# A change to a kernel

A Trainium2 kernel in raw Bass. Each change is traced through the code before it is run; then its result is given, and at the end why.

## The inputs

From the reference program:

~~~python
D_MODEL = 1024
BATCH = 1
SEQ = 512
DEPTH = 2
CHUNK = 64
N_MIXERS = 2
N_LAYERS_A = (DEPTH + 1) // 2
N_LAYERS_B = DEPTH // 2
EPS = 1e-6
DN_HEADS = 8
DN_DK = 128
DN_DV = 128
DN_CONV = 4
DN_QK = DN_HEADS * DN_DK
DN_V = DN_HEADS * DN_DV
DN_CONV_DIM = 2 * DN_QK + DN_V
DN_IN = DN_CONV_DIM + DN_V + 2 * DN_HEADS
SW_HEADS = 16
SW_KV_HEADS = 4
SW_HEAD_DIM = 64
SW_GROUPS = SW_HEADS // SW_KV_HEADS
SW_WINDOW = 128
SW_WINDOW_CHUNKS = SW_WINDOW // CHUNK
SW_IN = (SW_HEADS + 2 * SW_KV_HEADS) * SW_HEAD_DIM
ROPE_THETA = 10000.0
D_FF = 4 * D_MODEL
PLE_DIM = 256
kernel_name = "hybrid_deltanet_swa_sink_encoder"
_drawn_inputs = setup_inputs
def setup_inputs(seed: int = 0) -> dict:
    key = jax.random.key(seed)
    ks = jax.random.split(key, 24)
    f32 = jnp.float32
    nrm = lambda k, shape, scale: jax.random.normal(k, shape, f32) * scale
    return {
        "x": nrm(ks[0], (BATCH, SEQ, D_MODEL), 1.0),
        "p": nrm(ks[1], (DEPTH, BATCH, SEQ, PLE_DIM), 1.0),
        "positions": jax.random.randint(ks[2], (BATCH, 1), 0, 4096, jnp.int32)
                     + jnp.arange(SEQ, dtype=jnp.int32)[None, :],
        "norm_mix": 1.0 + nrm(ks[3], (DEPTH, D_MODEL), 0.02),
        "norm_mlp": 1.0 + nrm(ks[4], (DEPTH, D_MODEL), 0.02),
        "norm_ple": 1.0 + nrm(ks[5], (DEPTH, D_MODEL), 0.02),
        "norm_final": 1.0 + nrm(ks[6], (D_MODEL,), 0.02),
        "dn_w_in": nrm(ks[7], (N_LAYERS_A, D_MODEL, DN_IN), D_MODEL ** -0.5),
        "dn_conv_w": nrm(ks[8], (N_LAYERS_A, DN_CONV, DN_CONV_DIM), DN_CONV ** -0.5),
        "dn_a_log": jnp.log(jax.random.uniform(ks[9], (N_LAYERS_A, DN_HEADS), f32, 1.0, 16.0)),
        "dn_dt_bias": 1.0 + nrm(ks[10], (N_LAYERS_A, DN_HEADS), 0.1),
        "dn_norm_w": 1.0 + nrm(ks[11], (N_LAYERS_A, DN_DV), 0.02),
        "dn_w_out": nrm(ks[12], (N_LAYERS_A, DN_V, D_MODEL), DN_V ** -0.5),
        "sw_w_in": nrm(ks[13], (N_LAYERS_B, D_MODEL, SW_IN), D_MODEL ** -0.5),
        "sw_b_in": nrm(ks[14], (N_LAYERS_B, SW_IN), 0.02),
        "sw_sinks": nrm(ks[15], (N_LAYERS_B, SW_HEADS), 0.5),
        "sw_w_out": nrm(ks[16], (N_LAYERS_B, SW_HEADS * SW_HEAD_DIM, D_MODEL), (SW_HEADS * SW_HEAD_DIM) ** -0.5),
        "sw_b_out": nrm(ks[17], (N_LAYERS_B, D_MODEL), 0.02),
        "mlp_w_up": nrm(ks[18], (DEPTH, D_MODEL, D_FF), D_MODEL ** -0.5),
        "mlp_w_down": nrm(ks[19], (DEPTH, D_FF, D_MODEL), D_FF ** -0.5),
        "ple_w_proj": nrm(ks[20], (DEPTH, PLE_DIM, D_MODEL), PLE_DIM ** -0.5),
        "ple_w_gate": nrm(ks[21], (DEPTH, D_MODEL, D_MODEL), D_MODEL ** -0.5),
    }
def setup_inputs(seed=0):
    import zlib
    import numpy as np
    out = dict(_drawn_inputs(seed))
    spreads = {}
    factors = {'norm_mix': 3.163,
     'norm_mlp': 2.704,
     'norm_ple': 64.0,
     'norm_final': 7.349,
     'dn_dt_bias': 43.844,
     'dn_norm_w': 5.718,
     'sw_b_in': 13.629,
     'sw_sinks': 64.0,
     'sw_b_out': 39.712,
     'dn_a_log': 5.94}
    for name, (base, spread) in spreads.items():
        noise = np.random.default_rng([zlib.crc32(name.encode()), seed]).standard_normal(out[name].shape)
        drawn = base * np.exp(spread * noise) if base else spread * noise
        out[name] = __import__('jax').numpy.asarray(drawn.astype(out[name].dtype))
    for name, factor in factors.items():
        out[name] = (out[name] * factor).astype(out[name].dtype)
    return out
~~~

## The kernel

This version passes the check below. Parts that the changes do not touch are left out, as marked.

~~~python
import math
from contextlib import ExitStack
import numpy as np
import concourse.bass as bass
from concourse import mybir
F32 = mybir.dt.float32
F32R = mybir.dt.float32r
I32 = mybir.dt.int32
ALU = mybir.AluOpType
ACT = mybir.ActivationFunctionType
AX = mybir.AxisListType.X
P = 128
D = 1024
S = 512
KT = D // P
NT = S // P
CH = 64
# ... lines 18 to 21 left out
EARLY = HEADS_A - 2
HD = 64
KVH = 4
GRP = 4
HALF = HD // 2
# ... lines 27 to 32 left out
SCALE = HD ** -0.5
TWO_PI = (6.28125, 0.0019350051879882812, 3.019916050561733e-07)
def hybrid_trunk(nc, x, p, positions, norm_mix, norm_mlp, norm_ple, norm_final,
# ... lines 36 to 39 left out
    with ctx:
        def sb(name, shape, dt=F32):
            return ctx.enter_context(nc.sbuf_tensor(name, shape, dt))
        def sem(name):
            return ctx.enter_context(nc.semaphore(name))
        hT = sb("hT", [P, KT, S])
        aH, aL = sb("aH", [P, KT, S], F32R), sb("aL", [P, KT, S], F32R)
        bH, bL = sb("bH", [P, KT, S], F32R), sb("bL", [P, KT, S], F32R)
        wRaw = sb("wRaw", [P, 2, PW])
        wH, wL = sb("wH", [P, 2, PW], F32R), sb("wL", [P, 2, PW], F32R)
        psum = ctx.enter_context(nc.psum_tensor("psum", [P, 8, S], F32))
        bank = [psum[:, i, :] for i in range(8)]
        ropeC, ropeS = sb("ropeC", [P, S]), sb("ropeS", [P, S])
        ident = sb("ident", [P, P])
        ones = sb("ones", [P, P])
        rBC = sb("rBC", [P, S])
# ... lines 56 to 58 left out
        sqT = sb("sqT", [P, 2, S])
        sqSum = sb("sqSum", [P, S])
# ... lines 61 to 65 left out
        tile_done = sem("tile_done")
# ... lines 67 to 72 left out
        def load_square(sp, n, view):
            s = n % 2
            dst = wRaw[:, s, :].rearrange("p (k n) -> p k n", k=KT)
            for q in range(2):
                sp.dma_start(dst[:, 4 * q:4 * q + 4, :], view[:, 4 * q:4 * q + 4, :]).then_inc(panel_in[s], PANEL_INC // 2)
# ... lines 78 to 89 left out
        def panel_parts(w, slot, n, split):
# ... lines 91 to 93 left out
            if not (isinstance(n, int) and N_SW <= n <= N_SW + GRP):
                return [v]
            order = "p (k f g c) -> p k f g c" if split else "p (k g f c) -> p k f g c"
            v = v.rearrange(order, k=KT, f=2, g=KVH)
            return [v[:, :, f] for f in range(2)]
        def prep_hi(act, n, slot, extra=0):
# ... lines 100 to 104 left out
            last = [nc.scalar.copy(o, r) for o, r in zip(panel_parts(wH, slot, n, True), panel_parts(wRaw, slot, n, False))][-1]
            last.then_inc(panel_hi, 1)
        def prep_lo(dve, n, slot, half=None):
            if isinstance(n, int) and n >= N_END:
                return
            dve.wait_ge(panel_hi, n + 1)
            last = [nc.vector.tensor_tensor(o, r, h_.bitcast(F32), ALU.subtract)
                    for o, r, h_ in zip(*([v if half is None else v[:, half * v.shape[1] // 2:(half + 1) * v.shape[1] // 2]
                                           for v in panel_parts(w, slot, n, w is not wRaw)] for w in (wL, wRaw, wH)))][-1]
            if half != 0:
                last.then_inc(panel_lo, 1)
# ... lines 116 to 122 left out
        R_BK = R_BQ + 2 * GRP
        colsA, colsB = sb("colsA", [P, R_NORMW + 1]), sb("colsB", [P, R_BK + 2])
        sinks = sb("sinks", [P, KVH, GRP])
        vBias = sb("vBias", [P, KVH * HD])
# ... lines 127 to 130 left out
        work = sbd("work", [P, 10, S])
# ... lines 132 to 161 left out
        def consts_sp(sp):
# ... lines 163 to 176 left out
            for j in range(GRP):
                for f in range(2):
                    src = sw_b_in[0, 0:D].rearrange("(g j f i) -> j f g i", g=KVH, j=GRP, f=2)[j:j + 1, f]
                    sp.dma_start(rowsB[R_BQ + 2 * j + f:R_BQ + 2 * j + f + 1, :].rearrange("o (g i) -> o g i", g=KVH), src).then_inc(late_in, 16)
            for f in range(2):
                src = sw_b_in[0, D:D + KVH * HD].rearrange("(o g f i) -> o f g i", o=1, g=KVH, f=2)[:, f]
                sp.dma_start(rowsB[R_BK + f:R_BK + f + 1, :].rearrange("o (g i) -> o g i", g=KVH), src).then_inc(late_in, 16)
            sp.dma_start(sinks[:].rearrange("p g j -> p (g j)"), sw_sinks[0:1, :].to_broadcast([P, KVH * GRP])).then_inc(late_in, 16)
            sp.dma_start(vBias[:], sw_b_in[0:1, D + KVH * HD:].to_broadcast([P, KVH * HD])).then_inc(late_in, 16)
        N_CONST = 16 * (7 + 1 + 3)
        N_LATE = 16 * (2 + 2 * GRP + 2 + 2)
        posI = sbd("posI", [P, NT], I32)
        posF = sbd("posF", [P, NT])
        freq = sbd("freq", [P, HALF])
        ang = sbd("ang", [P, 2, NT, HALF])
        turn = sbd("turn", [P, 2, NT, HALF])
# ... lines 193 to 197 left out
        rope_ok = sem("rope_ok")
        def rope_dve(dve):
# ... lines 200 to 204 left out
            for s_ in range(2):
                v.tensor_tensor(ang[:, s_], posF[:].unsqueeze(2).to_broadcast([P, NT, HALF]),
                                freq[:].unsqueeze(1).to_broadcast([P, NT, HALF]), ALU.mult)
# ... lines 208 to 214 left out
            v.tensor_scalar(turn[:], turn[:], big, None, ALU.subtract)
            dve.drain()
            for part in TWO_PI:
                v.scalar_tensor_tensor(out=ang[:], in0=turn[:], scalar=-part, in1=ang[:], op0=ALU.mult, op1=ALU.add)
# ... lines 219 to 222 left out
        def rope_act(act):
            act.wait_ge(ang_ok, 1)
            for g in range(KVH):
                last = nc.scalar.activation(trig[:, :, :, g * HALF:(g + 1) * HALF], ang[:], ACT.Sin)
            last.then_inc(trig_ok, 1)
        def rope_act2(act):
            act.wait_ge(trig_done, 1)
            nc.scalar.copy(ropeC[:], bank[6])
            nc.scalar.copy(ropeS[:], bank[7]).then_inc(rope_ok, 1)
# ... lines 232 to 238 left out
        def consts_pool(pool):
# ... lines 240 to 252 left out
            for i in range(HALF):
                g.memset(freq[:, i:i + 1], float(np.float32(THETA) ** (-np.float32(2 * i) / np.float32(HD))))
# ... lines 255 to 265 left out
            keep(v, 0, [[-2, CH], [0, 2]], 1)
            keep(v, 0, [[2, CH], [0, 2]], -1)
            keep(v, -1, [[0, CH], [1, 2]], 0)
# ... lines 269 to 313 left out
        def first_tr_act(act):
            act.wait_ge(cols_done, 1)
            nc.scalar.copy(colsA[:], bank[4][:, 0:R_NORMW + 1]).then_inc(cols_ok, 1)
            act.drain()
            for k in range(KT):
                act.wait_ge(x_tr, KT + k + 1)
                nc.scalar.activation(aH[:, k, :], bank[XB[k % 4]], ACT.Copy, scale=gains[:, 0, k:k + 1]).then_inc(x_hi, 1)
# ... lines 321 to 324 left out
        def first_tr_dve(dve):
            dve.wait_ge(cols_ok, 1)
            for k in range(KT):
                dve.wait_ge(x_hi, k + 1)
                nc.vector.scalar_tensor_tensor(out=aL[:, k, :], in0=bank[XB[k % 4]], scalar=gains[:, 0, k:k + 1],
                                               in1=aH[:, k, :].bitcast(F32), op0=ALU.mult, op1=ALU.subtract).then_inc(x_lo, 1)
# ... lines 331 to 344 left out
        def gates_act(act):
            act.wait_ge(const_in, N_CONST)
            nc.scalar.copy(gwH[:], gw[:]).then_inc(gw_hi, 1)
        def gates_act2(act):
            act.wait_ge(gateT_done, 1)
            nc.scalar.copy(kHatT[0:GATE_COLS, :], bank[4][0:GATE_COLS, :]).then_inc(gateT_ok, 1)
            prep_hi(act, 1, 1)
            act.wait_ge(cols_done, 2)
            nc.scalar.copy(colsB[:], bank[7][:, 0:R_BK + 2]).then_inc(cols_ok, 1)
# ... lines 354 to 364 left out
        def gates_dve(dve):
            v = nc.vector
            dve.wait_ge(gw_hi, 1)
            v.tensor_tensor(gwL[:], gw[:], gwH[:].bitcast(F32), ALU.subtract).then_inc(gw_lo, 1)
# ... lines 369 to 399 left out
        def gates_pe(pe):
            pe.wait_ge(gw_lo, 1)
            pe.wait_ge(x_lo, KT)
            for k in range(KT):
                last = product(bank[4][0:GATE_COLS, :], gwH[:, k, :], gwL[:, k, :], aH[:, k, :], aL[:, k, :], k == 0, k == KT - 1)
            last.then_inc(gateT_done, 1)
        def gates_pe2(pe):
            pe.wait_ge(rope_ok, 1)
# ... lines 408 to 427 left out
        inv, decM = t4(xScaled[:, 1, 0:S]), t4(xScaled[:, 1, S:])
        invT, tMask = t4(xScaled[:, 2, 0:S]), t4(xScaled[:, 2, S:])
        solT = [t4(xScaled[:, 3, i * S:(i + 1) * S]) for i in range(2)]
        taps = sbd("taps", [P, CONV, S])
        kDec = [trig[:, i] for i in range(2)]
        vSc = sbd("vSc", [P, 2, NT, P])
        kHatT = sbd("kHatT", [P, S])
# ... lines 435 to 437 left out
        yF = sbd("yF", [P, S])
# ... lines 439 to 446 left out
        NL = len(LEVELS)
# ... lines 448 to 498 left out
        def load_dn(sp, h, j):
            for i in range(2):
                dst = wRaw[:, j, i * D:(i + 1) * D].rearrange("p (k n) -> p k n", k=KT)
                sp.dma_start(dst, dn_in_v[:, :, bass.ds(h * P + (2 * j + i) * D, P)]).then_inc(panel_in[j], PANEL_INC // 2)
# ... lines 503 to 507 left out
        def dn_out_sp(sp):
            for m in range(4):
                n = N_DNOUT + m
                sp.wait_ge(panel_lo, n - 1)
                dst = wRaw[:, n % 2, 0:EARLY * 256].rearrange("p (k n) -> p k n", k=EARLY)
                v = dn_w_out[0][0:EARLY * P, 256 * m:256 * m + 256].rearrange("(k p) n -> p k n", p=P)
                for q in range(2):
                    ks = slice(q * EARLY // 2, (q + 1) * EARLY // 2)
                    sp.dma_start(dst[:, ks, :], v[:, ks, :]).then_inc(panel_in[n % 2], PANEL_INC // 2)
# ... lines 517 to 525 left out
        def project_pe(pe, h, u0, u1, first=False):
            for u in range(u0, u1):
# ... lines 528 to 536 left out
                last = product(bank[b % 2], wH[:, b // 2, c:c + P], wL[:, b // 2, c:c + P],
                               aH[:, k, :], aL[:, k, :], k == 0, k == KT - 1)
                if k == KT - 1:
                    last.then_inc(tile_done, 1)
        def out_early_pe(pe, u0, u1):
            for u in range(u0, u1):
                m, k = u // EARLY, u % EARLY
                n = N_DNOUT + m // 2
                if k == 0:
# ... lines 546 to 549 left out
                    elif m == 1:
# ... lines 551 to 562 left out
        def taps_act(act, h, b, first=False):
# ... lines 564 to 566 left out
            for c in range(CONV):
                last = nc.scalar.activation(taps[:, c, c:S], bank[b % 2][:, 0:S - c], ACT.Copy,
# ... lines 569 to 582 left out
        def silu_dve(dve, h, b, s, reused):
            dve.wait_ge(tanh_ok, 4 * h + (1, 2, 4)[b])
            if reused:
                if b == 0:
                    dve.wait_ge(ws_done, 3 * h - 3)
                elif b == 2:
# ... lines 589 to 612 left out
        def dn_step_pe(pe, b, a, p, s, out0=None):
            done = [0 if out0 is None else out0]
            def fill(n):
# ... lines 616 to 618 left out
                elif out0 is not None:
# ... lines 620 to 759 left out
        def dn_step_act(act, b, a, p, s, n):
# ... lines 761 to 766 left out
            def tail(part):
                if b is None:
                    return
                if part == 0:
                    act.wait_ge(o_ok, 4 * b + 4)
                    c_.activation(oSq, oTok[:], ACT.Square).then_inc(osq_ok, 1)
                else:
                    act.wait_ge(y_ok, b + 1)
                    c_.copy(bH[:, b, :], yF[:]).then_inc(yh_ok, 1)
            def inverse(i):
                act.wait_ge(xtr_done, (NL + 1) * a + i + 1)
                dst = inv if i == 0 else solT[1 - s] if i == NL else invT
                c_.copy(dst, t4(bank[BZ])).then_inc(xtr_ok, 1)
# ... lines 780 to 814 left out
        def dn_step_dve(dve, b, a, p, s, n, reused):
            v = nc.vector
            tt, stt = v.tensor_tensor, v.scalar_tensor_tensor
# ... lines 818 to 829 left out
            def advance(n):
# ... lines 831 to 842 left out
                else:
                    dve.wait_ge(oq_ok, 3 * b + n)
                    tt(oTok[:, n, :], oTok[:, n, :], bank[BO][:, P:2 * P], ALU.add).then_inc(o_ok, 1)
            def tail(part):
                if b is None:
                    return
                if part == 0:
                    tt(os4[:, 1, :], rq[:, s, :], rq[:, s, :], ALU.mult)
# ... lines 851 to 853 left out
                    tt(os4[:, 0, :], os4[:, 0, :], os4[:, 1, :], ALU.mult)
                    dve.drain()
                    v.tensor_scalar(os4[:, 0, :], os4[:, 0, :], 1.0 / (P * P), EPS, ALU.mult, ALU.add).then_inc(os_ok, 1)
                elif part == 1:
# ... lines 858 to 861 left out
                    tt(oTok[:], oTok[:], bc(os4[:, 3, :]), ALU.mult).then_inc(on_ok, 1)
                elif part == 2:
                    dve.wait_ge(otr_done, b + 1)
                    stt(out=yF[:], in0=bank[BS], scalar=normW, in1=zF[s], op0=ALU.mult, op1=ALU.mult).then_inc(y_ok, 1)
                else:
                    dve.wait_ge(yh_ok, b + 1)
                    tt(bL[:, b, :], yF[:], bH[:, b, :].bitcast(F32), ALU.subtract).then_inc(yl_ok, 1)
            def masked(i):
                dve.wait_ge(t_done, NL * a + i + 1)
                tt(tMask, t4(bank[BY]), bm(maskLev[:, i, :]), ALU.mult).then_inc(t_ok, 1)
            def grown(i):
                dve.wait_ge(p_done, NL * a + i + 1)
                tt(inv, inv, t4(bank[BX]), ALU.subtract).then_inc(x_ok, 1)
            if a is None:
# ... lines 876 to 884 left out
                prep_lo(dve, n, n % 2)
# ... lines 886 to 898 left out
            tt(cK[:, a_, :], kc[:, 0, :], hc[:, a_, B_, :], ALU.mult).then_inc(c_ok, 1)
# ... lines 900 to 902 left out
            prep_lo(dve, n, 1, 0)
            dve.wait_ge(decC_ok, a + 1)
            dve.wait_ge(kk_done, a + 1)
            tt(lowT, t4(bank[BZ]), decC, ALU.mult)
            residual(1)
            dve.drain()
            tt(invT, lowT, bm(maskPair[:]), ALU.mult)
            solved(1)
            dve.drain()
            tt(invT, bm(ident[:]), invT, ALU.subtract).then_inc(x1_ok, 1)
            advance(1)
            dve.wait_ge(ktr_done, a + 1)
            tt(kDec[a_], t4(bank[BY]), bc(hc[:, a_, ED_, :]), ALU.mult).then_inc(kd_ok, 1)
            residual(2)
            prep_lo(dve, n, 1, 1)
# ... lines 918 to 922 left out
            tt(attT[a_], t4(bank[BX]), decM, ALU.mult).then_inc(att_ok, 1)
# ... lines 924 to 934 left out
            for i in range(1, NL):
                masked(i)
                if p is not None:
                    if i == 1:
                        silu_dve(dve, p, 0, s, reused)
                    elif i == 4:
                        silu_dve(dve, p, 1, s, reused)
                elif i in (2, 4):
# ... lines 943 to 946 left out
                if i == VTR:
                    dve.wait_ge(vtr_done, a + 1)
                    dve.wait_ge(vs_ok, a + 1)
                    tt(vSc[:, a_], t4(bank[BZ]), bc(kc[:, 1, :]), ALU.mult).then_inc(vs_tok, 1)
# ... lines 951 to 954 left out
                if i in (2, 3):
                    prep_lo(dve, n + 1, 0, i - 2)
            tail(3)
            if p is None:
                out_early_dve(dve, 4)
                prep_lo(dve, n + 2, 1)
# ... lines 961 to 1008 left out
        def dn_dve(dve):
            for b in range(2):
                silu_dve(dve, 0, b, 0, False)
            prep_lo(dve, 2, 0)
# ... lines 1013 to 1035 left out
        acc = sb("acc", [P, KT, S])
        pleT = sb("pleT", [P, KT, S])
# ... lines 1038 to 1042 left out
        pH, pL = sbm("pH", [P, 2, S], F32R), sbm("pL", [P, 2, S], F32R)
        hid = sbm("hid", [P, 2, S])
        hid2 = sbm("hid2", [P, 2, S])
        rSq = sbm("rSq", [P, S])
        diag = sbm("diag", [P, NT, P])
        gA2, gB2 = sbm("gA2", [P, 2, S]), sbm("gB2", [P, 2, S])
# ... lines 1049 to 1058 left out
        n_ok = sem("n_ok")
# ... lines 1060 to 1070 left out
        X_A, X_B = (aH, aL), (bH, bL)
# ... lines 1072 to 1082 left out
        def next_dve(dve, u, m):
# ... lines 1084 to 1086 left out
            nc.vector.scalar_tensor_tensor(out=NEXT[u][1][:, m, :], in0=hT[:, m, :], scalar=gains[:, u + 1, m:m + 1],
                                           in1=NEXT[u][0][:, m, :].bitcast(F32), op0=ALU.mult, op1=ALU.subtract).then_inc(next_lo, 1)
# ... lines 1089 to 1105 left out
        def norm_dve(dve, u):
            dve.wait_ge(n_sum, u + 1)
            if u == 5:
                nc.vector.tensor_reduce(sums5[:], bank[7][:, 0:3 * NT].rearrange("p (t i) -> p t i", i=3), AX, ALU.add)
                dve.drain()
                nc.vector.tensor_scalar(msq[:, 0:NT], sums5[:], 1.0 / D, EPS, ALU.mult, ALU.add).then_inc(n_ms, 1)
                dve.wait_ge(n_r, u + 1)
                return
            nc.vector.tensor_scalar(msq[:, 0:NT], bank[7][:, 0:NT], 1.0 / D, EPS, ALU.mult, ALU.add).then_inc(n_ms, 1)
            dve.wait_ge(n_r, u + 1)
            nc.vector.tensor_tensor(diag[:], ident[:].unsqueeze(1).to_broadcast([P, NT, P]),
                                    rCol.unsqueeze(2).to_broadcast([P, NT, P]), ALU.mult).then_inc(n_diag, 1)
# ... lines 1118 to 1120 left out
        def norm_act(act, u):
            act.wait_ge(n_bc, u + 1)
            nc.scalar.copy(rBC[:], bank[7]).then_inc(n_ok, 1)
        def panel_tile(slot, k, c):
            return slice(k * 256 + c * P, k * 256 + c * P + P)
        def out_pe(pe, n0, u, X, ready):
            for m in range(KT):
# ... lines 1128 to 1132 left out
                for k in range(KT):
                    if m == 0:
                        ready(pe, k)
# ... lines 1136 to 1143 left out
        def out_dve(dve, n0, u, bias):
            for m in range(KT):
                if m % 2 == 0:
                    prep_lo(dve, n0 + m // 2 + 1, (n0 + m // 2 + 1) % 2)
# ... lines 1148 to 1153 left out
        def dn_last_pe(pe):
            pe.wait_ge(panel_lo, N_DNLAST + 1)
            s = N_DNLAST % 2
            def part(m, k):
# ... lines 1158 to 1161 left out
            for m in range(4):
                part(m, 0)
            pe.wait_ge(yl_ok, EARLY + 2)
            for m in range(4):
                part(m, 1).then_inc(tile_done, 1)
            for m in range(4, KT):
                pe.wait_ge(res_ok, m - 3)
                part(m, 0)
                part(m, 1).then_inc(tile_done, 1)
# ... lines 1171 to 1176 left out
        def dn_last_dve(dve):
            prep_lo(dve, N_MLP0, N_MLP0 % 2)
# ... lines 1179 to 1228 left out
        def up_dve(dve, i, g, n0, Y, extra):
            for m in range(KT):
                if m % 2 == 0:
                    prep_lo(dve, n0 + 8 * g + m // 2 + 1, (n0 + m // 2 + 1) % 2)
# ... lines 1233 to 1236 left out
                nc.vector.tensor_tensor(Y[1][:, m, :], hid2[:, m % 2, :], Y[0][:, m, :].bitcast(F32), ALU.subtract).then_inc(hid_lo, 1)
        def down_dve(dve, i, g, n0, u, last, extra):
            for m in range(KT):
                if m % 2 == 0:
                    prep_lo(dve, n0 + 8 * g + 4 + m // 2 + 1, (n0 + m // 2 + 1) % 2)
# ... lines 1242 to 1277 left out
        def mlp_dve(dve, i, n0, u, X, Y):
            extra = tiles_before(n0) - 2 * n0
            up_dve(dve, i, 0, n0, Y, extra)
            norm_dve(dve, u - 1)
# ... lines 1282 to 1288 left out
            dve.wait_ge(n_ok, norms_bc(u - 1))
# ... lines 1290 to 1292 left out
        def norms_bc(u):
            return u + 1
        def mlp_sp(sp, i, n0):
            up, down = mlp_w_up[i], mlp_w_down[i]
            with sp.Fori(0, GROUPS) as g:
# ... lines 1298 to 1304 left out
                for j in range(4):
                    n = n0 + 8 * g + 4 + j
                    sp.wait_ge(panel_lo, n - 1)
                    for q in range(2):
                        v = down[bass.ds(g * D + q * S, S), 256 * j:256 * j + 256].rearrange("(k p) n -> p k n", p=P)
# ... lines 1310 to 1316 left out
                for t in range(NT):
                    last = nc.tensor.transpose(bank[2 + c][:, rng(t)], pTok[:, t, rng(c)], ident[:])
                last.then_inc(ptr_done, 1)
        def ple_in_act(act, i):
            for c in range(2):
                act.wait_ge(ptr_done, 2 * i + c + 1)
                nc.scalar.copy(pH[:, c, :], bank[2 + c]).then_inc(p_hi, 1)
        def ple_in_dve(dve, i):
            for c in range(2):
                dve.wait_ge(p_hi, 2 * i + c + 1)
                nc.vector.tensor_tensor(pL[:, c, :], bank[2 + c], pH[:, c, :].bitcast(F32), ALU.subtract).then_inc(p_lo, 1)
        def ple_pe(pe, i, n0, u, X):
            pe.wait_ge(panel_lo, n0 + 1)
            pe.wait_ge(p_lo, 2 * i + 2)
            for m in range(KT):
                if m >= 4:
                    pe.wait_ge(ple_ok, 8 * i + m - 3)
                for k in range(2):
                    c = slice(k * D + m * P, k * D + m * P + P)
                    last = product(bank[m % 4], wH[:, n0 % 2, c], wL[:, n0 % 2, c], pH[:, k, :], pL[:, k, :], k == 0, k == 1)
                last.then_inc(tile_done, 1)
            norm_pe_sum(pe, u - 1)
            for m in range(KT):
                n = n0 + 1 + m // 2
                if m % 2 == 0:
                    pe.wait_ge(panel_lo, n + 1)
                if m >= 2:
                    pe.wait_ge(gate_in, 8 * i + m - 1)
                for k in range(KT):
                    if m == 0:
                        pe.wait_ge(next_lo, 8 * u - 8 + k + 1)
                    c = panel_tile(0, k, m % 2)
                    last = product(bank[4 + m % 2], wH[:, n % 2, c], wL[:, n % 2, c], X[0][:, k, :], X[1][:, k, :], k == 0, k == KT - 1)
                last.then_inc(tile_done, 1)
                if m == 0:
                    norm_pe_bc(pe, u - 1)
        def ple_act(act, i, n0, u):
            for m in range(KT):
                if m == 4:
                    prep_hi(act, n0 + 1, (n0 + 1) % 2)
                act.wait_ge(tile_done, tiles_before(n0) + m + 1)
                nc.scalar.copy(pleT[:, m, :], bank[m % 4]).then_inc(ple_ok, 1)
            norm_act(act, u - 1)
            for m in range(KT):
                if m % 2 == 0:
                    prep_hi(act, n0 + 2 + m // 2, (n0 + 2 + m // 2) % 2)
                act.wait_ge(gate_in, 8 * i + m + 1)
                nc.scalar.activation(gB2[:, m % 2, :], gA2[:, m % 2, :], ACT.Tanh, scale=0.5).then_inc(gate_th, 1)
                if m:
                    next_act(act, u, m - 1)
            next_act(act, u, KT - 1)
        def ple_dve(dve, i, n0, u):
            prep_lo(dve, n0 + 1, (n0 + 1) % 2)
            norm_dve(dve, u - 1)
            def finish(m):
                dve.wait_ge(gate_th, 8 * i + m + 1)
                dve.wait_ge(ple_ok, 8 * i + m + 1)
                nc.vector.scalar_tensor_tensor(out=pleT[:, m, :], in0=gB2[:, m % 2, :], scalar=1.0, in1=pleT[:, m, :],
                                               op0=ALU.add, op1=ALU.mult)
                dve.drain()
                nc.vector.scalar_tensor_tensor(out=hT[:, m, :], in0=pleT[:, m, :], scalar=0.5, in1=hT[:, m, :],
                                               op0=ALU.mult, op1=ALU.add).then_inc(res_ok, 1)
            for m in range(KT):
                if m % 2 == 0:
                    prep_lo(dve, n0 + 2 + m // 2, (n0 + 2 + m // 2) % 2)
                dve.wait_ge(tile_done, tiles_before(n0 + 1) + m + 1)
                if m == 0:
                    dve.wait_ge(n_ok, norms_bc(u - 1))
                nc.vector.tensor_tensor(gA2[:, m % 2, :], bank[4 + m % 2], rBC[:], ALU.mult).then_inc(gate_in, 1)
                finish(m)
                if m:
                    next_dve(dve, u, m - 1)
            next_dve(dve, u, KT - 1)
        def ple_sp(sp, i, n0):
            v = ple_w_proj[i].rearrange("(k p) n -> p k n", p=P)
            dst = wRaw[:, n0 % 2, :].rearrange("p (k n) -> p k n", k=2)
            sp.wait_ge(panel_lo, n0 - 1)
            for q in range(2):
                sp.dma_start(dst[:, q, :], v[:, q, :]).then_inc(panel_in[n0 % 2], PANEL_INC // 2)
            for j in range(4):
# ... lines 1397 to 1403 stand in the diff
        vT = pleT[:, 0:2, :].rearrange("p a b -> p (a b)").rearrange("p (t c) -> p t c", t=NT)
        vMix = pleT[:, 2:4, :].rearrange("p a b -> p (a b)").rearrange("p (t c) -> p t c", t=NT)
        probs = [acc[:, i, :].rearrange("p (e k) -> p e k", e=GRP) for i in range(2)]
        probsT = [acc[:, 4 + i, :] for i in range(2)]
        t1, t2, rot = pleT[:, 2, :], pleT[:, 3, :], [pleT[:, 4 + i, :] for i in range(4)]
        mxs = sqSum[:, 0:12 * GRP].rearrange("p (s a j) -> p s a j", s=2, a=6)
        qk_t = sem("qk_t")
# ... lines 1411 to 1420 stand in the diff
        mx_ok = sem("mx_ok")
        ex_ok = sem("ex_ok")
        pr_ok = sem("pr_ok")
        ptr2_done = sem("ptr2_done")
        pt_ok = [sem("pt_ok0"), sem("pt_ok1")]
        vm_ok = sem("vm_ok")
        pv_done = sem("pv_done")
        o_hi = sem("o_hi")
        o_lo = sem("o_lo")
        ATB = NT * KVH
        def load_rotary(sp, j):
            n = N_SW + 1 + j
            v = sw_w_in[0][:, 0:D].rearrange("(k p) (g j c) -> p j g k c", p=P, g=KVH, j=GRP)
            dst = wRaw[:, n % 2, :].rearrange("p (k g c) -> p k g c", k=KT, g=KVH)
            for g in range(KVH):
                sp.dma_start(dst[:, :, g], v[:, j, g]).then_inc(panel_in[n % 2], PANEL_INC // KVH)
        def load_mixer_out(sp, j):
            n = N_SWOUT + j
            dst = wRaw[:, n % 2, :].rearrange("p (a j n) -> p a j n", a=2, j=GRP)
            src = sw_w_out[0][:, 256 * j:256 * j + 256].rearrange("(a r j d) n -> a r d j n", a=2, r=2, j=GRP)
# ... lines 1441 to 1460 stand in the diff
                if 1 <= j <= GRP:
# ... lines 1462 to 1475 stand in the diff
        def att_pe(pe, u, X):
            n0 = N_SW
            for j in range(GRP + 1):
                n = n0 + j
                pe.wait_ge(panel_lo, n + 1)
                for f in range(2):
                    if j:
                        pe.wait_ge(qk_t, 2 * j - 1 + f)
                    for k in range(KT):
                        if j == 0 and f == 0:
                            pe.wait_ge(next_lo, 8 * u - 8 + k + 1)
                        wv = [w[:, n % 2, panel_tile(0, k, f)] for w in (wH, wL)]
                        last = product(bank[f], wv[0], wv[1], X[0][:, k, :], X[1][:, k, :], k == 0, k == KT - 1)
                    last.then_inc(tile_done, 1)
                    if j == 0 and f == 0:
                        norm_pe_sum(pe, u - 1)
                if j == 0:
                    norm_pe_bc(pe, u - 1)
            n = n0 + GRP + 1
            pe.wait_ge(panel_lo, n + 1)
            for t in range(NT):
                for k in range(KT):
                    w = [w_[:, n % 2, k * 256:(k + 1) * 256] for w_ in (wH, wL)]
                    o = bank[2 + t // 2][:, (t % 2) * 256:(t % 2) * 256 + 256]
                    nc.tensor.matmul(o, X[0][:, k, rng(t)], w[0], start=(k == 0), stop=False)
                    nc.tensor.matmul(o, X[1][:, k, rng(t)], w[0], start=False, stop=False)
# ... lines 1502 to 1514 stand in the diff
                rows = slice((g // 2) * HD, (g // 2 + 1) * HD)
# ... lines 1516 to 1528 stand in the diff
                if g % 2 == 0 and i >= 4:
                    pe.wait_ge(o_lo, i // 2 - 1)
                o = bank[6 + i // 2 % 2][(g % 2) * HD:(g % 2 + 1) * HD]
                d = slice(g * HD, (g + 1) * HD)
                if t:
                    pe.wait_ge(vm_ok, t)
                    nc.tensor.matmul(o[:, 0:2 * P], vMix[:, t, d], probsT[i % 2][:, 0:2 * P], start=True, stop=True)
# ... lines 1536 to 1547 stand in the diff
                for e in range(GRP):
                    nk = P if t or e >= 2 else CH
                    last = nc.tensor.transpose(bank[4 + i % 2][0:nk, rng(e)], probs[i % 2][:, e, 0:nk], ident[:])
                last.then_inc(ptr2_done, 1)
                if i:
                    values(i - 1)
# ... lines 1554 to 1570 stand in the diff
                act.wait_ge(mx_ok, i + 1)
                if i >= 2:
                    act.wait_ge(ptr2_done, i - 1)
                for e in range(GRP):
                    nk = P if t or e >= 2 else CH
                    last = a_.activation(probs[i % 2][:, e, 0:nk], bank[i % 4][:, e * P:e * P + nk], ACT.Exp, bias=mx[:, 3, e:e + 1],
                                         scale=SCALE, accum_out=mx[:, 4, e:e + 1])
                last.then_inc(sc_read, 1)
                a_.activation(mx[:, 5, :], mx[:, 2, :], ACT.Exp).then_inc(ex_ok, 1)
            def keep(i):
                act.wait_ge(ptr2_done, i + 1)
                if i < KVH:
                    a_.copy(probsT[i % 2][0:CH, 0:2 * P], bank[4 + i % 2][0:CH, 0:2 * P])
                    a_.copy(probsT[i % 2][:, 2 * P:], bank[4 + i % 2][:, 2 * P:]).then_inc(pt_ok[0], 1)
                else:
                    a_.copy(probsT[i % 2], bank[4 + i % 2]).then_inc(pt_ok[0], 1)
            def out_hi(i):
                t, g = i // KVH, i % KVH
                if g % 2:
                    act.wait_ge(pv_done, i + 1)
                    a = g // 2
                    a_.copy(O[0][:, GRP * a:GRP * a + GRP, rng(t)].rearrange("p j (c q) -> p j c q", c=2),
                            bank[6 + i // 2 % 2].rearrange("p (c j q) -> p j c q", c=2, j=GRP)).then_inc(o_hi, 1)
            exps(0)
            for i in range(ATB):
                if i + 1 < ATB:
                    exps(i + 1)
                if i % 2 == 0:
                    keep(i)
                if i >= 2:
                    out_hi(i - 2)
                if i == KVH:
                    prep_hi(act, N_SWOUT, N_SWOUT % 2)
            for i in range(ATB - 2, ATB):
                out_hi(i)
        def att_dve(dve, u, O):
# ... lines 1607 to 1624 stand in the diff
                    dve.wait_ge(qk_lo, 2 * j)
                st(out=rot[0], in0=t1, scalar=b1, in1=ropeC[:], op0=ALU.add, op1=ALU.mult)
                st(out=rot[1], in0=t2, scalar=b2, in1=ropeS[:], op0=ALU.add, op1=ALU.mult)
                st(out=rot[2], in0=t2, scalar=b2, in1=ropeC[:], op0=ALU.add, op1=ALU.mult)
                st(out=rot[3], in0=t1, scalar=b1, in1=ropeS[:], op0=ALU.add, op1=ALU.mult)
                dve.drain()
                tt(rot[0], rot[0], rot[1], ALU.subtract).then_inc(qk_r, 1)
# ... lines 1632 to 1640 stand in the diff
                    v.tensor_copy(sinks2[rows, :, c, :], sinks[rows].rearrange("p g (b r) -> p g b r", r=2)[:, :, :, a])
            for t in range(NT):
                dve.wait_ge(tile_done, tiles_before(n0 + GRP + 1) + t // 2 + 1)
                st(out=vT[:, t, :], in0=bank[2 + t // 2][:, (t % 2) * 256:(t % 2) * 256 + 256], scalar=rCol[:, t:t + 1],
                   in1=vBias[:], op0=ALU.mult, op1=ALU.add).then_inc(v_ok, 1)
            def maxima(i):
                t, g, mx = i // KVH, i % KVH, mxs[:, i % 2]
                dve.wait_ge(sc_done, i + 1)
                src = bank[i % 4].rearrange("p (e k) -> p e k", e=GRP)
                if t:
                    v.tensor_reduce(mx[:, 0, :], src, AX, ALU.max)
                else:
                    v.tensor_reduce(mx[:, 0, 0:2], src[:, 0:2, 0:CH], AX, ALU.max)
                    v.tensor_reduce(mx[:, 0, 2:4], src[:, 2:4], AX, ALU.max)
                dve.drain()
                st(out=mx[:, 1, :], in0=mx[:, 0, :], scalar=SCALE, in1=sinks2[:, g].rearrange("p c b -> p (c b)"), op0=ALU.mult, op1=ALU.max)
                dve.drain()
                tt(mx[:, 2, :], sinks2[:, g].rearrange("p c b -> p (c b)"), mx[:, 1, :], ALU.subtract)
                v.tensor_scalar(mx[:, 3, :], mx[:, 1, :], -1.0, None, ALU.mult).then_inc(mx_ok, 1)
            def out_lo(i):
                t, g = i // KVH, i % KVH
                if g % 2:
                    a = g // 2
                    dve.wait_ge(o_hi, i // 2 + 1)
                    hi, lo = (o[:, GRP * a:GRP * a + GRP, rng(t)].rearrange("p j (c q) -> p j c q", c=2) for o in O)
                    tt(lo, bank[6 + i // 2 % 2].rearrange("p (c j q) -> p j c q", c=2, j=GRP), hi.bitcast(F32), ALU.subtract).then_inc(o_lo, 1)
            maxima(0)
            maxima(1)
            for i in range(ATB):
                mx = mxs[:, i % 2]
                dve.wait_ge(ex_ok, i + 1)
                tt(mx[:, 0, :], mx[:, 4, :], mx[:, 5, :], ALU.add)
                dve.drain()
                v.reciprocal(mx[:, 1, :], mx[:, 0, :])
                dve.drain()
                if i < KVH:
                    tt(probs[i % 2][:, 0:2, 0:CH], probs[i % 2][:, 0:2, 0:CH], mx[:, 1, 0:2].unsqueeze(2).to_broadcast([P, 2, CH]), ALU.mult)
                    tt(probs[i % 2][:, 2:4], probs[i % 2][:, 2:4], mx[:, 1, 2:4].unsqueeze(2).to_broadcast([P, 2, P]), ALU.mult).then_inc(pr_ok, 1)
                else:
                    tt(probs[i % 2], probs[i % 2], mx[:, 1, :].unsqueeze(2).to_broadcast([P, GRP, P]), ALU.mult).then_inc(pr_ok, 1)
                if i + 2 < ATB:
                    dve.drain()
                    maxima(i + 2)
                if i % 2:
                    dve.wait_ge(ptr2_done, i + 1)
                    if i < KVH:
                        v.tensor_copy(probsT[1][0:CH, 0:2 * P], bank[5][0:CH, 0:2 * P])
                        v.tensor_copy(probsT[1][:, 2 * P:], bank[5][:, 2 * P:]).then_inc(pt_ok[1], 1)
                    else:
                        v.tensor_copy(probsT[1], bank[5]).then_inc(pt_ok[1], 1)
                if i >= 2:
                    out_lo(i - 2)
                if i == KVH:
                    prep_lo(dve, N_SWOUT, N_SWOUT % 2)
            for i in range(ATB - 2, ATB):
                out_lo(i)
        def att_pool(pool):
            for t in range(1, NT):
                pool.wait_ge(v_ok, t + 1)
                nc.gpsimd.tensor_copy(vMix[0:CH, t, :], vT[0:CH, t, :])
                nc.gpsimd.tensor_copy(vMix[CH:P, t, :], vT[CH:P, t - 1, :]).then_inc(vm_ok, 1)
        out_v = out[0]
        ftr_done = sem("ftr_done")
        fout_ok = [sem("fout_ok0"), sem("fout_ok1")]
        def final_pe(pe):
            def part(src, i):
                for t in range(NT):
                    last = nc.tensor.matmul(bank[7][:, 3 * t + i:3 * t + i + 1], src[:, rng(t)], ones[:, 0:1], start=True, stop=True)
                return last
            def turn_back(i):
                t, hf = i // 2, i % 2
                if i >= 6:
                    pe.wait_ge(fout_ok[i % 2], 1)
                for k in range(4):
                    last = nc.tensor.transpose(bank[i % 6][:, rng(k)], acc[:, 4 * hf + k, rng(t)], ident[:])
                last.then_inc(ftr_done, 1)
            pe.wait_ge(sq_used, 8 * 5 + 6)
            part(sqSum, 0)
            pe.wait_ge(sq_done, 8 * 5 + 7)
            part(sqT[:, 0, :], 1)
            pe.wait_ge(sq_done, 8 * 5 + 8)
            part(sqT[:, 1, :], 2).then_inc(n_sum, 1)
# ... lines 1723 to 1734 left out
        def final_sp(sp):
            for i in range(2 * NT):
                t, hf = i // 2, i % 2
                sp.wait_ge(fout_ok[hf], t + 1)
                sp.dma_start(out_v[t * P:(t + 1) * P, hf * S:(hf + 1) * S], pleT[:, i, :]).then_inc(out_done, 16)
# ... lines 1740 to 1787 left out
        def _(dve):
# ... lines 1789 to 1794 left out
            prep_lo(dve, 0, 0)
            gates_dve2(dve)
            prep_lo(dve, 1, 1)
# ... lines 1798 to 1805 left out
            norm_dve(dve, 5)
# ... lines 1807 to 1824 left out
def kernel(**inputs):
# ... lines 1826 to 1835 left out
    args.append(nc.dram_tensor("out_0", (1, S, D), F32, kind="ExternalOutput").ap())
# ... lines 1837 to 1839 left out
~~~

## The check

Each version is built for the chip and then run in the instruction-level simulator with its race detector on. The run must end, and the outputs must be finite and agree with the reference within bounds. A version can fail by a data race, a semaphore race, a deadlock, NaN or inf, wrong values, a read of memory that it has not written, or a refusal by the build. The simulator fills memory that was never written with NaN and refuses most reads of bytes that still belong to an earlier tile.

## Change 1, to the kernel above

~~~diff
--- before.py
+++ after.py
@@ -1397,7 +1397,16 @@
                 sp.wait_ge(panel_lo, n0 + j)
                 load_square(sp, n0 + 1 + j, square_panel(ple_w_gate[i], 0, 256 * j))
         mlp_mem.close()
-        qkHi, qkLo = [[a[:, 2 * i:2 * i + 2, :] for i in range(4)] for a in (aH, aL)]
+        def stack_parts(a):
+            rows = [a[:, 2 * i:2 * i + 2, :].rearrange("p a b -> p (a b)") for i in range(4)]
+            return [[rows[0][:, f * S:(f + 1) * S] for f in range(2)], rows[1:3], [rows[3], rows[0]]]
+        qkHi, qkLo = stack_parts(aH), stack_parts(aL)
+        def placed(parts, j, f):
+            if j == 0:
+                return parts[0][f].rearrange("p (o m c) -> p m o c", o=2, c=CH)
+            return parts[1 + (j - 1) // 2][f].rearrange("p (n r c) -> p n r c", r=2, c=CH)[:, :, (j - 1) % 2]
+        def by_chunk(rows, j):
+            return rows.rearrange("p (m o c) -> p m o c", o=2, c=CH) if j == 0 else rows.rearrange("p (n c) -> p n c", c=CH)
         qS = sb("qS", [P, 2, 2, 2, S // CH, 2, CH], F32R)
         kS = sb("kS", [P, 4 * S + 2 * P], F32R)
         sinks2 = sb("sinks2", [P, KVH, 2, 2])
@@ -1411,10 +1420,9 @@
         qk_r = sem("qk_r")
         qk_hi = sem("qk_hi")
         qk_lo = sem("qk_lo")
-        hi_moved = [sem("hi_moved0"), sem("hi_moved1")]
-        lo_moved = [sem("lo_moved0"), sem("lo_moved1")]
-        k_hi_moved = [sem("k_hi_moved0"), sem("k_hi_moved1")]
-        k_lo_moved = [sem("k_lo_moved0"), sem("k_lo_moved1")]
+        hi_moved = [sem("k_hi_moved"), sem("qa_hi_moved"), sem("qb_hi_moved")]
+        lo_moved = [sem("k_lo_moved"), sem("qa_lo_moved"), sem("qb_lo_moved")]
+        MOVED = 16 * 2 * KVH
         v_ok = sem("v_ok")
         sc_done = sem("sc_done")
         sc_read = sem("sc_read")
@@ -1441,20 +1449,18 @@
             for a in range(2):
                 for r in range(2):
                     sp.dma_start(dst[r * HD:(r + 1) * HD, a], src[a, r]).then_inc(panel_in[n % 2], PANEL_INC // 4)
-        def stack(queue, j, f, i):
-            ready, part, moved = ((qk_hi, qkHi, hi_moved if j else k_hi_moved), (qk_lo, qkLo, lo_moved if j else k_lo_moved))[i]
-            queue.wait_ge(ready, 2 * j + f + 1)
-            for g in range(KVH):
-                src = part[j % 4][g * HALF:(g + 1) * HALF, f, :].bitcast(F32)
-                r = (g // 2) * HD + f * HALF
-                if j:
-                    dst = qS[r:r + HALF, (j - 1) // 2, g % 2, i, :, (j - 1) % 2, :]
-                    queue.dma_start(dst.bitcast(F32), src.rearrange("p (n c) -> p n c", c=CH)).then_inc(moved[f], 16)
-                    continue
-                c0 = (2 * (g % 2) + i) * S
-                for odd in range(2):
-                    dst = kS[r:r + HALF, c0 + odd * S // 2:c0 + (odd + 1) * S // 2].rearrange("p (m c) -> p m c", c=CH)
-                    queue.dma_start(dst.bitcast(F32), src.rearrange("p (m o c) -> p m o c", o=2, c=CH)[:, :, odd]).then_inc(moved[f], 16)
+        def stack(queue, w, i):
+            ready, part, moved = ((qk_hi, qkHi, hi_moved), (qk_lo, qkLo, lo_moved))[i]
+            for f in range(2):
+                queue.wait_ge(ready, 4 * w + f + 1)
+                for g in range(KVH):
+                    src = part[w][f][g * HALF:(g + 1) * HALF].bitcast(F32)
+                    r = (g // 2) * HD + f * HALF
+                    if w:
+                        dst = qS[r:r + HALF, w - 1, g % 2, i].rearrange("p n r c -> p (n r c)")
+                    else:
+                        dst = kS[r:r + HALF, (2 * (g % 2) + i) * S:(2 * (g % 2) + i + 1) * S]
+                    queue.dma_start(dst.bitcast(F32), src).then_inc(moved[w], 16)
         def att_sp(sp):
             for j in range(GRP + 2):
                 sp.wait_ge(panel_lo, N_SW + j - 1)
@@ -1462,14 +1468,10 @@
                     load_rotary(sp, j - 1)
                 else:
                     load_square(sp, N_SW + j, square_panel(sw_w_in[0], 0, D + (256 if j else 0)))
-                if j in (2, 3):
-                    stack(sp, 0, j - 2, 0)
-                elif j >= 4:
-                    for f in range(2):
-                        stack(sp, j - 3, f, 0)
-            for j in range(3, GRP + 1):
-                for f in range(2):
-                    stack(sp, j, f, 0)
+                if j == GRP:
+                    stack(sp, 0, 0)
+            stack(sp, 1, 0)
+            stack(sp, 2, 0)
             for j in range(4):
                 sp.wait_ge(panel_lo, N_SWOUT + j - 1)
                 load_mixer_out(sp, j)
@@ -1502,13 +1504,7 @@
                     last = nc.tensor.matmul(o, X[0][:, k, rng(t)], w[1], start=False, stop=(k == KT - 1))
                 if t % 2:
                     last.then_inc(tile_done, 1)
-            for f in range(2):
-                pe.wait_ge(k_hi_moved[f], 16 * KVH * 2)
-                pe.wait_ge(k_lo_moved[f], 16 * KVH * 2)
-                pe.wait_ge(hi_moved[f], 16 * KVH * GRP)
-                pe.wait_ge(lo_moved[f], 16 * KVH * GRP)
-            pe.wait_ge(v_ok, NT)
-            def scores(i):
+            def scores(i, heads=range(2)):
                 t, g = i // KVH, i % KVH
                 if i >= 4:
                     pe.wait_ge(sc_read, i - 3)
@@ -1516,13 +1512,14 @@
                 for c in range(2):
                     apart = S // 2 if c else S // 2 - CH
                     nk = 2 if c or t else 1
-                    for jp in range(2):
+                    for jp in heads:
                         o = bank[i % 4][:, (2 * c + jp) * P:(2 * c + jp) * P + nk * CH].rearrange("p (a k) -> p a k", a=nk)
                         q = [qS[rows, jp, g % 2, part, 2 * t + c].rearrange("p r c -> p (r c)") for part in range(2)]
                         k = [kS[rows, (2 * (g % 2) + part) * S + t * CH:(2 * (g % 2) + part) * S + t * CH + 2 * apart]
                              .rearrange("p (a k) -> p a k", a=2)[:, 0:nk, 0:CH] for part in range(2)]
                         last = product(o, q[0], q[1], k[0], k[1], True, True)
-                last.then_inc(sc_done, 1)
+                if 1 in heads:
+                    last.then_inc(sc_done, 1)
             def values(i):
                 t, g = i // KVH, i % KVH
                 pe.wait_ge(pt_ok[i % 2], i // 2 + 1)
@@ -1536,12 +1533,22 @@
                 else:
                     nc.tensor.matmul(o[:, 0:2 * P], vT[0:CH, 0, d], probsT[i % 2][0:CH, 0:2 * P], start=True, stop=True)
                 nc.tensor.matmul(o[:, 2 * P:4 * P], vT[:, t, d], probsT[i % 2][:, 2 * P:4 * P], start=True, stop=True).then_inc(pv_done, 1)
-            scores(0)
-            scores(1)
+            for w in range(2):
+                pe.wait_ge(hi_moved[w], MOVED)
+                pe.wait_ge(lo_moved[w], MOVED)
+            pe.wait_ge(qk_t, 2 * GRP + 2)
+            for i in range(4):
+                if i == 2:
+                    pe.wait_ge(v_ok, NT)
+                scores(i, [0])
+            pe.wait_ge(hi_moved[2], MOVED)
+            pe.wait_ge(lo_moved[2], MOVED)
+            scores(0, [1])
+            scores(1, [1])
             for i in range(ATB):
                 t = i // KVH
                 if i + 2 < ATB:
-                    scores(i + 2)
+                    scores(i + 2, [1] if i < 2 else range(2))
                 pe.wait_ge(pr_ok, i + 1)
                 if i >= 2:
                     pe.wait_ge(pt_ok[i % 2], i // 2)
@@ -1554,17 +1561,22 @@
             values(ATB - 1)
         def att_act(act, u, O):
             n0 = N_SW
+            def upper(j):
+                for f in range(2):
+                    act.wait_ge(qk_r, 2 * j + f + 1)
+                    if j == 3 and f:
+                        act.wait_ge(hi_moved[0], MOVED)
+                    nc.scalar.copy(placed(qkHi, j, f), by_chunk(rot[2 * f], j)).then_inc(qk_hi, 1)
             for j in range(GRP + 1):
                 prep_hi(act, n0 + j + 1, (n0 + j + 1) % 2)
                 if j == 0:
                     norm_act(act, u - 1)
-                for f in range(2):
-                    act.wait_ge(qk_r, 2 * j + f + 1)
-                    if j >= 4:
-                        act.wait_ge(k_hi_moved[f], 16 * KVH * 2)
-                    nc.scalar.copy(qkHi[j % 4][:, f, :], rot[2 * f]).then_inc(qk_hi, 1)
-                for f in range(2):
-                    stack(act, j, f, 1)
+                if j in (2, 4):
+                    stack(act, j // 2 - 1, 1)
+                if j:
+                    upper(j - 1)
+            upper(GRP)
+            stack(act, 2, 1)
             a_ = nc.scalar
             def exps(i):
                 t, mx = i // KVH, mxs[:, i % 2]
@@ -1607,18 +1619,18 @@
             v = nc.vector
             n0 = N_SW
             tt, st = v.tensor_tensor, v.scalar_tensor_tensor
+            prep_lo(dve, n0 + 1, (n0 + 1) % 2)
+            norm_dve(dve, u - 1)
+            dve.wait_ge(n_ok, norms_bc(u - 1))
+            dve.wait_ge(rope_ok, 1)
             for j in range(GRP + 1):
-                prep_lo(dve, n0 + j + 1, (n0 + j + 1) % 2)
-                if j == 0:
-                    norm_dve(dve, u - 1)
                 dve.drain()
-                if j == 0:
-                    dve.wait_ge(n_ok, norms_bc(u - 1))
-                    dve.wait_ge(rope_ok, 1)
                 r0 = R_BQ + 2 * (j - 1) if j else R_BK
                 for f, tf in enumerate((t1, t2)):
                     dve.wait_ge(tile_done, tiles_before(n0 + j) + f + 1)
                     tt(tf, bank[f], rBC[:], ALU.mult).then_inc(qk_t, 1)
+                if j < GRP:
+                    prep_lo(dve, n0 + j + 2, (n0 + j + 2) % 2)
                 dve.drain()
                 b1, b2 = colsB[:, r0:r0 + 1], colsB[:, r0 + 1:r0 + 2]
                 if j:
@@ -1632,9 +1644,9 @@
                 tt(rot[2], rot[2], rot[3], ALU.add).then_inc(qk_r, 1)
                 for f in range(2):
                     dve.wait_ge(qk_hi, 2 * j + f + 1)
-                    if j >= 4:
-                        dve.wait_ge(k_lo_moved[f], 16 * KVH * 2)
-                    tt(qkLo[j % 4][:, f, :], rot[2 * f], qkHi[j % 4][:, f, :].bitcast(F32), ALU.subtract).then_inc(qk_lo, 1)
+                    if j == 3 and f:
+                        dve.wait_ge(lo_moved[0], MOVED)
+                    tt(placed(qkLo, j, f), by_chunk(rot[2 * f], j), placed(qkHi, j, f).bitcast(F32), ALU.subtract).then_inc(qk_lo, 1)
             for a in range(2):
                 rows = slice(a * CH, (a + 1) * CH)
                 for c in range(2):
~~~

### Trace

1. Hunks in order.
 - `qkHi`/`qkLo` become `stack_parts(aH)`/`stack_parts(aL)`: four 1024-wide rows, with `placed` and `by_chunk` as views.
 - `hi_moved`/`lo_moved` become three semaphores each, indexed by group w (k, q1-2, q3-4), with `MOVED = 128`.
 - `stack(queue, w, i)` copies a whole group into `kS` or `qS`.
 - `att_sp` calls the k stack at `j == GRP` and the q stacks after the panels.
 - `att_pe` loses the block of waits, and `scores` gains `heads`. The jp=0 halves of units 0..3 run early on banks 0..3; the jp=1 halves follow.
 - `att_act` delays `upper(j)` by one iteration and stacks lo parts at j=2, j=4 and the end.
 - `att_dve` moves `prep_lo`, hoists the norm, and guards with `lo_moved[0]`.

2. Shapes of `placed`. For j=0, `rows[0][:, f*512:(f+1)*512]` viewed as `(o m c)` with o=2, c=64 gives m=4, so [P,4,2,64]; `by_chunk` of rot gives [P,4,2,64] as well. Chunk 2m+o lands at o*256+m*64, which is what the old DMA produced with `c0 + odd * S // 2`. For j=1..4 the view `(n r c)` of 1024 gives n=8, sliced to [P,8,64], matching `by_chunk`. Indices: j=1,2 give parts[1], r=0,1; j=3,4 give parts[2], r=0,1. Three free dims with a permutation already occur in `out_lo`'s `tt` and `out_hi`'s copy, on the same two engines. The operands are legal in SBUF.

3. DMA shapes. For w=0, src is [32,512] and dst is `kS` from (2*(g%2)+i)*512, width 512. For w=1, src is [32,1024] and dst is `qS[r:r+32, 0, g%2, i]` as 8*2*64 = 1024. The old write went to `[..., (j-1)//2, g%2, i, :, (j-1)%2, :]`, the same order n, r, c. Layouts agree for every head.

4. Counts. `qk_hi` and `qk_lo` reach 2j+f+1. Group 0 waits for 1 and 2; group 1 waits 5 and 6, which are j=2 f=0 and f=1, with j=1's 3 and 4 already in; group 2 waits 9 and 10 (j=4). Each `moved[w]` gets 2 f × 4 g × 16 = 128 = `MOVED`. All waiters ask for the full 128, so the DMA section's warning in the Trainium skill ("DMA: Bandwidth & Descriptors") about partial counts from several transfers on one semaphore does not bite.

5. Is `rows[0]` overwritten while still read? parts[2][1] is `rows[0]`, which holds both k parts. The first write is j=3, f=1. ACT waits `hi_moved[0] >= 128` there; DVE waits `lo_moved[0] >= 128` before its own. j=4, f=1 follows on the same engines. DVE also read the k hi values in its j=0 subtraction; ACT waited `qk_lo >= 2` in `stack(act, 0, 1)` at j=2, so those reads are finished. `rows[3]` is fresh at j=3. Closed.

6. Can ACT's copy for j=2 collide with DVE's reading of j=1 in `rows[1]`? The bytes are disjoint, and `upper(2)` waits `qk_r >= 5`, incremented after DVE's j=1 subtractions and drains. rot is rewritten by DVE for j+1 only after `qk_hi >= 2j+f+1`, meaning ACT has read it. The `t1`/`t2` read-after-write keeps its `dve.drain()`, now after the moved `prep_lo`; the overwrite in the next trip has the drain at the loop top.

7. Does the new order of panel splitting deadlock? Panels are n0..n0+5. DVE prepares n0+1 before the loop and n0+2..n0+5 at j=0..3: the same set.
 - ACT j=0: `prep_hi(n0+1)`, norm. PE runs both tiles of panel n0 without a `qk_t` wait, then the broadcast. DVE gets `n_ok`.
 - DVE j=0: tiles, `prep_lo(n0+2)` needs ACT j=1's `prep_hi(n0+2)`, which stands ahead of `upper(0)`. SP loaded n0+2 at `panel_lo >= n0+1`. Then rot, `qk_r`, `upper(0)`, `qk_lo` 1 and 2.
 - ACT j=2: `prep_hi(n0+3)`, then the stack waits `qk_lo >= 2`, which DVE j=0 gives without needing anything later of ACT. DVE j=1 meanwhile has its panel_hi for n0+3.
 - ACT j=4: `prep_hi(n0+5)` needs SP's load at j=5, behind `stack(sp, 0, 0)`, which needs only `qk_hi >= 2`, and `panel_lo >= n0+4`, given at DVE j=1. Then `stack(act, 1, 1)` needs `qk_lo >= 6` from DVE j=2; `upper(2)` was at ACT j=3. Then `upper(3)`; its f=1 wait is on DMAs SP issued at its j=4.
 - DVE j=3's wait on `lo_moved[0]` is on DMAs ACT issued at j=2.
 The body of `prep_hi` is left out; its calls keep their order. No cycle appears.

8. Is wL's slot free at `prep_lo(n0+j+2)`? It is slot of panel n0+j, and DVE has just waited for both tiles of that panel. PE is done reading it.

9. PE's early scores. They need q group 1 and k: waits on w=0 and 1, hi and lo, at 128. Banks 0 and 1: last read by DVE for j=4, `qk_t` total 2*5 = 10 = `2 * GRP + 2`. Banks 2 and 3 hold v; `v_ok >= NT` stands before i=2. DVE's v reads need `tile_done` of v, which PE issued earlier, so that wait cannot hang. `values` reads `vT` after the same wait.

10. Does splitting heads spoil a bank? jp=0 writes columns 0 and 256, jp=1 columns 128 and 384 of the bank. The Trainium skill ("PSUM — Partial Sum Buffer") says `first_mm` clears bits over the whole bank but not data, so jp=0's finished sums remain; every product is started and stopped by itself, with no group left open. Each bank i%4 keeps one g and so one row tile, so no two row tiles meet in a bank.

11. `sc_done`: incremented only when 1 is in heads. Order: units 0, 1 before the loop, 2 and 3 at i=0 and 1, then unit 4 at i=2 after `sc_read >= 1`. DVE's `maxima(i)` waits i+1. Per the TensorE page of the Trainium skill, matmuls complete in program order, so the increment covers jp=0 too. DVE does not touch banks 2 or 3 until `sc_done` 3 and 4, and PE no longer writes them then.

12. Does O overwrite source rows too early? `out_hi` waits `pv_done`, after PE waited hi and lo of all three groups. `out_lo` follows `o_hi`. Covered, even where O aliases aH and aL. Semaphores fall from eight to six, and no tensor grows.

13. Weighing: every retimed access has an ordering line. The riskiest is the reuse of `rows[0]` by the f=1 part of heads 3 and 4, closed by `act.wait_ge(hi_moved[0], MOVED)` and `dve.wait_ge(lo_moved[0], MOVED)`; next is the early score write to banks 0..3, closed by `qk_t` and `v_ok`. The forecast is that the version passes.

Verdict before the run: it passes the check (chance of passing: 88 in 100).

### Result

The version passed the check. It also gave the right result on a Trainium2 chip.

## Why change 1 passed

A near version failed with a data race:

~~~text
PsumBankConflict: PSUM bank conflict (core 0): PE WRITE(psum) and the earlier DVE READ(psum) both use PSUM bank 0, partitions 0-31, and nothing orders them: the earlier instruction is DVE instruction #763 and engine PE is only synchronized with DVE instructions through #754.
Prior Instruction I-3927 : DVE TensorTensor wait:S[tile_done]>=137 out=[dt.float32@pleT_set+1024:[[4096, 128], [1, 512]]] in=[dt.float32@psum_set:[[4096, 128], [1, 512]], dt.float32@rBC_set:[[512, 128], [1, 512]]] op=AluOpType.mult  update:S[qk_t]++1
[cut]
~~~

From that version to this one:

~~~diff
--- before.py
+++ after.py
@@ -1537,4 +1537,5 @@
                 pe.wait_ge(hi_moved[w], MOVED)
                 pe.wait_ge(lo_moved[w], MOVED)
+            pe.wait_ge(qk_t, 2 * GRP + 2)
             for i in range(4):
                 if i == 2:
~~~

The easiest place to break is the early score write. `scores(0, [0])` writes bank 0 and `scores(1, [0])` writes bank 1, and DVE empties those two banks for the last query head (j = 4) with `tt(tf, bank[f], rBC[:], ALU.mult).then_inc(qk_t, 1)`.

Before the change, PE waited for `hi_moved[f]` and `lo_moved[f]` at `16 * KVH * GRP`. That covered the copies of j = 4, which come after those reads. The new waits for groups 0 and 1 cover only j = 0 to 2, and the projection loop itself waits for `qk_t` no higher than 8. `pe.wait_ge(qk_t, 2 * GRP + 2)` asks for 10, which only the j = 4, f = 1 read supplies.

The near version lacks exactly that line. Its message names a DVE TensorTensor that reads PSUM, writes `pleT_set+1024` (this is `t1`, so f = 0) and increments `qk_t`, against a PE write to bank 0. PE was synchronized only through #754, while the read is #763; the likely source of #754 is the `panel_lo` increment in DVE's j = 3 trip.

The rule is in the message, and the Trainium skill's PSUM page agrees: two engines on one bank and quadrant must be ordered. `v_ok` at `NT` does the same for banks 2 and 3.

The trace in hindsight. The forecast was right. Step 9 decided it: it named the j = 4 reads of banks 0 and 1 and counted 2*5 = 10 against `2 * GRP + 2`, the very wait the near version lacks. Step 5 closed the reuse of `rows[0]`, and step 11 the `sc_done` count. Step 7 rested partly on the unprinted body of `prep_hi`, and step 10 on the unprinted body of `product`. The pass settles step 7's deadlock doubt in the simulator; the run on the chip also gave right values.

To carry over. When a wait on late copies is split so that PE may start earlier, list the PSUM banks of the first early writes and check that the last DVE read of each is still awaited, since the old wait may have covered it only through a chain.
